# A change to a kernel

A Trainium2 kernel in Tile for eight cores. Each change is traced through the code before it is run; then its result is given, and at the end why.

## The inputs

From the reference program:

~~~python
D_MODEL = 1024
BATCH = 1
SEQ = 512
DEPTH = 1
M_HEADS = 4
M_V_WIDTH = 2 * D_MODEL
M_QK_WIDTH = D_MODEL
M_DV = M_V_WIDTH // M_HEADS
M_DK = M_QK_WIDTH // M_HEADS
M_CHUNK = 128
CONV_K = 4
A_HEADS = D_MODEL // 128
A_DH = 64
A_QK_WIDTH = A_HEADS * 2 * A_DH
A_V_WIDTH = A_HEADS * 2 * A_DH
Q_BLOCK = 128
REL_BUCKETS = 32
REL_MAX_DIST = 128
EPS = 1e-6
SPLITS = (M_QK_WIDTH, M_QK_WIDTH, M_V_WIDTH, M_V_WIDTH, M_V_WIDTH, M_HEADS, M_HEADS,
          A_QK_WIDTH, A_QK_WIDTH, A_V_WIDTH, A_V_WIDTH, D_MODEL, D_MODEL)
N_IN = 3 * M_QK_WIDTH - M_QK_WIDTH + 3 * M_V_WIDTH + 2 * M_HEADS + 2 * A_QK_WIDTH + 2 * A_V_WIDTH + 2 * D_MODEL
kernel_name = "hybrid_mlstm_diffattn_gated_block"
_drawn_inputs = setup_float32
def setup_float32(seed: int = 0) -> dict:
    key = jax.random.key(0)
    ks = jax.random.split(key, 24)
    nrm = jax.random.normal
    f32 = jnp.float32
    x = nrm(ks[0], (BATCH, SEQ, D_MODEL), f32)
    c = nrm(ks[1], (BATCH, D_MODEL), f32)
    norm_g = 1.0 + 0.05 * nrm(ks[2], (DEPTH, D_MODEL), f32)
    w_ada = 0.5 * D_MODEL ** -0.5 * nrm(ks[3], (DEPTH, D_MODEL, 3 * D_MODEL), f32)
    b_ada = 0.02 * nrm(ks[4], (DEPTH, 3 * D_MODEL), f32)
    w_in = D_MODEL ** -0.5 * nrm(ks[5], (DEPTH, D_MODEL, N_IN), f32)
    b_i = 0.1 * nrm(ks[6], (DEPTH, M_HEADS), f32)
    b_f = jnp.linspace(3.0, 6.0, M_HEADS, dtype=f32)[None] + 0.1 * nrm(ks[7], (DEPTH, M_HEADS), f32)
    b_if = jnp.concatenate([b_i, b_f], axis=-1)
    conv_w = CONV_K ** -0.5 * nrm(ks[8], (DEPTH, CONV_K, 2 * M_QK_WIDTH), f32)
    conv_b = 0.02 * nrm(ks[9], (DEPTH, 2 * M_QK_WIDTH), f32)
    mnorm_g = 1.0 + 0.05 * nrm(ks[10], (DEPTH, M_V_WIDTH), f32)
    w_proj_m = M_V_WIDTH ** -0.5 * nrm(ks[11], (DEPTH, M_V_WIDTH, D_MODEL), f32)
    lam_q1 = 0.1 * nrm(ks[12], (DEPTH, A_DH), f32)
    lam_k1 = 0.1 * nrm(ks[13], (DEPTH, A_DH), f32)
    lam_q2 = 0.1 * nrm(ks[14], (DEPTH, A_DH), f32)
    lam_k2 = 0.1 * nrm(ks[15], (DEPTH, A_DH), f32)
    anorm_g = 1.0 + 0.05 * nrm(ks[16], (DEPTH, A_V_WIDTH), f32)
    w_proj_a = A_V_WIDTH ** -0.5 * nrm(ks[17], (DEPTH, A_V_WIDTH, D_MODEL), f32)
    w_out = D_MODEL ** -0.5 * nrm(ks[18], (DEPTH, D_MODEL, D_MODEL), f32)
    rel_bias = 0.5 * nrm(ks[19], (REL_BUCKETS, A_HEADS), f32)
    final_g = 1.0 + 0.05 * nrm(ks[20], (D_MODEL,), f32)
    return {"x": x, "c": c, "norm_g": norm_g, "w_ada": w_ada, "b_ada": b_ada, "w_in": w_in,
            "b_if": b_if, "conv_w": conv_w, "conv_b": conv_b, "mnorm_g": mnorm_g, "w_proj_m": w_proj_m,
            "lam_q1": lam_q1, "lam_k1": lam_k1, "lam_q2": lam_q2, "lam_k2": lam_k2, "anorm_g": anorm_g,
            "w_proj_a": w_proj_a, "w_out": w_out, "rel_bias": rel_bias, "final_g": final_g}
def setup_float32(seed=0):
    import zlib
    import numpy as np
    out = dict(_drawn_inputs(seed))
    spreads = {}
    factors = {'norm_g': 5.159,
     'b_ada': 4.244,
     'conv_b': 186.133,
     'mnorm_g': 8.0,
     'lam_q1': 8.0,
     'lam_k1': 5.171,
     'lam_q2': 64.0,
     'lam_k2': 8.0,
     'anorm_g': 8.0,
     'rel_bias': 3.319}
    for name, (base, spread) in spreads.items():
        noise = np.random.default_rng([zlib.crc32(name.encode()), seed]).standard_normal(out[name].shape)
        drawn = base * np.exp(spread * noise) if base else spread * noise
        out[name] = __import__('jax').numpy.asarray(drawn.astype(out[name].dtype))
    for name, factor in factors.items():
        out[name] = (out[name] * factor).astype(out[name].dtype)
    return out
def setup_inputs():
    return {k: jnp.asarray(v).astype(jnp.bfloat16) for k, v in setup_float32(0).items()}
~~~

## The kernel

This version passes the check below.

~~~python
import math
import numpy as np
import concourse.bass as bass
from concourse import mybir
BF = mybir.dt.bfloat16
F32 = mybir.dt.float32
I32 = mybir.dt.int32
ALU = mybir.AluOpType
ACT = mybir.ActivationFunctionType
AX = mybir.AxisListType
GROUPS = [list(range(8))]
EPS = 1e-6
BIG = 1e30
ALL8 = ("core_a", "core_b", "hbm")
def input_shard_spec():
    return {
        "w_ada": (None, None, ALL8),
        "b_ada": (None, ALL8),
        "mnorm_g": (None, ALL8),
        "anorm_g": (None, ALL8),
        "rel_bias": (None, ALL8),
    }
def _t5_bucket(n):
    max_exact = 16
    nf = np.maximum(n, 1).astype(np.float32)
    large = max_exact + (
        np.log(nf / np.float32(max_exact)) / np.float32(math.log(128 / max_exact)) * np.float32(16)
    ).astype(np.int32)
    large = np.minimum(large, 31)
    return np.where(n < max_exact, n, large)
def _const_pack():
    import ml_dtypes
    r = np.arange(128)
    ident = (r[:, None] == r[None, :]).astype(np.float32)
    anti = (r[:, None] == 127 - r[None, :]).astype(np.float32)
    tri = (r[:, None] <= r[None, :]).astype(np.float32)
    sel = ((r[:, None] % 64) == (r[None, :] % 64)).astype(np.float32) / 1024.0
    mask = np.where(r[:, None] > r[None, :], BIG, 0.0).astype(np.float32)
    pack = np.concatenate([ident, sel, anti, tri, mask], axis=1).astype(ml_dtypes.bfloat16)
    m = np.arange(640)
    rel = 511 - m
    oh = np.zeros((33, 640), np.float32)
    buck = _t5_bucket(np.maximum(rel, 0))
    for i in range(640):
        if rel[i] >= 0:
            oh[buck[i], i] = 1.0
        else:
            oh[32, i] = 1.0
    return pack, oh.astype(ml_dtypes.bfloat16)
def kernel(tc, ins, outs):
    nc = tc.nc
    pack_np, oh_np = _const_pack()
    pack_d = nc.inline_tensor(pack_np, name="cpack")
    oh_d = nc.inline_tensor(oh_np, name="onehot")
    pid = nc.sync.partition_id()
    hd = pid // 2
    pidv = nc.vector.partition_id()
    hdv = pidv // 2
    from contextlib import ExitStack
    with ExitStack() as st:
        P = st.enter_context(tc.tile_pool(name="sb", bufs=1))
        R2 = st.enter_context(tc.tile_pool(name="rot", bufs=2))
        PS = st.enter_context(tc.tile_pool(name="ps", bufs=1, space=bass.MemoryType.PSUM))
        ET = mybir.EngineType
        st.enter_context(tc.manual_schedule(engines={ET.PE, ET.Activation, ET.DVE, ET.SP}))
        DR = st.enter_context(tc.tile_pool(name="dr", bufs=1, space=bass.MemoryType.DRAM))
        def sb(shape, dt, name, tag=None):
            return P.tile(shape, dt, name=name, **({"tag": tag} if tag else {}))
        def pa(name):
            return PS.tile([128, 512], F32, name=name, tag="a", bufs=4)
        def pb(name):
            return PS.tile([128, 512], F32, name=name, tag="b", bufs=4)
        def bfv(t, b):
            return t[:].bitcast(BF).rearrange("p (b c) -> p b c", b=b)
        V, S, G, T = nc.vector, nc.scalar, nc.gpsimd, nc.tensor
        cp = sb([128, 640], BF, "cp")
        S.dma_start(out=cp[:, 0:256], in_=pack_d[:, 0:256])
        ident = cp[:, 0:128]
        anti = cp[:, 256:384]
        maskb = cp[:, 512:640]
        prm = sb([32, 128], BF, "prm")
        S.dma_start(out=prm[0:8, :], in_=ins["c"][0].rearrange("(r p) -> r p", p=128))
        ohs = sb([33, 640], BF, "ohs")
        tabc = sb([33, 1], BF, "tabc")
        V.memset(tabc[:], -BIG)
        xs = sb([128, 512], BF, "xs")
        for h in range(2):
            nc.sync.dma_start(
                out=xs[64 * h : 64 * h + 64, :], in_=ins["x"][0][bass.ds(64 * pid, 64), 512 * h : 512 * h + 512]
            )
        ada = sb([128, 8, 384], BF, "ada", "r6")
        adv = ins["w_ada"][0].rearrange("(k p) n -> p k n", p=128)
        for q in range(4):
            nc.sync.dma_start(out=ada[:, 2 * q : 2 * q + 2, :], in_=adv[:, 2 * q : 2 * q + 2, :])
        S.dma_start(out=prm[8:16, :], in_=ins["norm_g"][0].rearrange("(r p) -> r p", p=128))
        S.dma_start(out=prm[16:19, :], in_=ins["b_ada"][0].rearrange("(r p) -> r p", p=128))
        xt = sb([128, 4, 1024], BF, "xt", "r8")
        xv = ins["x"][0].rearrange("(i p) n -> p i n", p=128)
        for i in range(4):
            nc.sync.dma_start(out=xt[:, i, :], in_=xv[:, i, :])
        warm = sb([128, 512], BF, "warm")
        V.memset(warm[:], 0.0)
        wt = sb([128, 1], F32, "wt")
        V.memset(wt[:], 0.0)
        S.activation(wt[:], wt[:], ACT.Exp)
        onesf = sb([128, 128], F32, "onesf")
        V.memset(onesf[:], 1.0)
        vext = sb([128, 4, 257], BF, "vext")
        V.memset(vext[:, :, 256:257], 1.0)
        raws = [sb([128, 515], BF, f"raw{f}") for f in range(4)]
        for f in range(4):
            V.memset(raws[f][:, 0:3], 0.0)
        zero4 = sb([128, 4], F32, "zero4")
        V.memset(zero4[:], 0.0)
        lfp = sb([128, 4], F32, "lfp")
        V.memset(lfp[:, 0:1], 0.0)
        self_ = sb([128, 128], F32, "self")
        V.tensor_copy(self_[:], cp[:, 128:256])
        def dummies(n, name):
            t = pb("warm" + name)
            for i in range(n):
                T.matmul(t[:], lhsT=warm[:, 0:128], rhs=warm[:], start=True, stop=True)
        def rsqrt(x, n, name, out=None):
            out = x if out is None else out
            y = R2.tile([128, n], F32, name="rq_y" + name, tag="rqy" + name)
            t = R2.tile([128, n], F32, name="rq_t" + name, tag="rqt" + name)
            xh = R2.tile([128, n], F32, name="rq_x" + name, tag="rqx" + name)
            V.tensor_single_scalar(y[:].bitcast(I32), x.bitcast(I32), 1, ALU.logical_shift_right)
            V.tensor_scalar(y[:].bitcast(I32), y[:].bitcast(I32), -1.0, 1597463007.0, ALU.mult, ALU.add)
            V.tensor_scalar_mul(xh[:], x, -0.5)
            for it in range(2):
                if n == 1:
                    V.tensor_scalar(t[:], y[:], y[:], xh[:], ALU.mult, ALU.mult)
                else:
                    V.tensor_mul(t[:], y[:], y[:])
                    V.tensor_mul(t[:], t[:], xh[:])
                V.scalar_tensor_tensor(out if it == 1 else y[:], t[:], 1.5, y[:], ALU.add, ALU.mult)
        def gather(out_ap, in_ap, stream, pattern, rearr=False):
            with tc.collective(replica_groups=GROUPS, shared_outs=[out_ap], sems=1, stream=stream) as cc:
                (recv,) = cc.sems
                kw = {"rearrange": pattern} if rearr else {"repeat": pattern}
                inc = cc.remote_dma_broadcast_einops(out_ap, in_ap, remote_sem=recv, **kw)
                cc.wait_inc(recv, inc, acquire=[out_ap])
        dummies(7, "0")
        p = pb("prmt")
        T.transpose(bfv(p, 1)[:, 0, 0:8], prm[0:8, :], ident[0:8, 0:8])
        cc0 = sb([128, 8], F32, "cc0")
        V.tensor_copy(cc0[:], bfv(p, 1)[:, 0, 0:8])
        th = sb([128, 8], F32, "cth")
        S.activation(th[:], cc0[:], ACT.Tanh, scale=0.5)
        ch = sb([128, 8], F32, "ch")
        V.tensor_scalar_mul(ch[:], cc0[:], 0.5)
        cact = sb([128, 8], F32, "cact")
        V.scalar_tensor_tensor(cact[:], th[:], 1.0, ch[:], ALU.add, ALU.mult)
        chl = sb([128, 8, 2], BF, "chl")
        V.tensor_copy(chl[:, :, 0], cact[:])
        V.tensor_sub(chl[:, :, 1], cact[:], chl[:, :, 0])
        j0 = R2.tile([128, 512], BF, name="jx0", tag="junk")
        xss = sb([128, 1], F32, "xss")
        S.activation(j0[:], xs[:], ACT.Square, accum_out=xss[:])
        dummies(2, "a")
        ssr = pb("ssr")
        T.matmul(ssr[:, 0:64], lhsT=xss[:].to_broadcast([128, 128]), rhs=self_[:, 0:64], start=True, stop=True)
        mpk = sb([128, 67], F32, "mpk")
        xr = sb([128, 64], F32, "xr")
        V.tensor_scalar_add(xr[:], ssr[:, 0:64], EPS)
        rsqrt(xr[:], 64, "x", mpk[:, 0:64])
        p = pb("modp")
        for q in range(4):
            for j in range(3):
                c0 = 8 * j + 2 * q
                for k in range(2 * q, 2 * q + 2):
                    T.matmul(
                        p[:, c0 : c0 + 2],
                        lhsT=ada[:, k, 128 * j : 128 * j + 128],
                        rhs=chl[:, k, :],
                        start=k == 2 * q,
                        stop=k == 2 * q + 1,
                    )
            if q < 3:
                dummies(1, f"m{q}")
        pp = pb("prmt2")
        T.transpose(bfv(pp, 1)[:, 0, 0:19], prm[0:19, :], ident[0:19, 0:19])
        pc = sb([128, 19], F32, "pc")
        V.tensor_copy(pc[:], bfv(pp, 1)[:, 0, 0:19])
        msum = sb([128, 3], F32, "msum")
        V.reduce_sum(msum[:], p[:, 0:24].rearrange("p (j q) -> p j q", j=3), axis=AX.X)
        V.tensor_add(mpk[:, 64:67], msum[:], pc[:, 16:19])
        modg = sb([128, 8, 67], F32, "modg")
        gather(modg[:], mpk[:], "mod", "R p f -> S p R f")
        rrep = modg[:, :, 0:64]
        wA = sb([128, 8, 1024], BF, "wA", "r16b")
        w_q, w_k, w_vg = wA[:, :, 0:256], wA[:, :, 256:512], wA[:, :, 512:904]
        V.tensor_copy(w_q[0:1, 0, 0:1], mpk[0:1, 64:65])
        xT = [pa(f"xT{i}") for i in range(4)]
        for i in range(4):
            for k in range(8):
                T.transpose(
                    bfv(xT[k // 2], 2)[:, k % 2, 128 * i : 128 * i + 128],
                    xt[:, i, 128 * k : 128 * k + 128],
                    ident,
                )
        dummies(3, "1")
        win = ins["w_in"][0].rearrange("(k p) n -> p k n", p=128)
        def wload(tile_ap, off, width, k0=0, k1=8):
            nc.sync.dma_start(out=tile_ap, in_=win[:, k0:k1, bass.ds(off, width)])
        for q in range(2):
            wload(w_q[:, 4 * q : 4 * q + 4, :], 256 * hd, 256, 4 * q, 4 * q + 4)
            wload(w_k[:, 4 * q : 4 * q + 4, :], 1024 + 256 * hd, 256, 4 * q, 4 * q + 4)
        nc.sync.dma_start(out=tabc[0:32, :], in_=ins["rel_bias"][:, :])
        nc.sync.dma_start(out=ohs[:], in_=oh_d[:, :])
        rrow = sb([1, 640], BF, "rrow")
        TT = sb([128, 512], BF, "TT")
        w_qa = sb([128, 8, 128], BF, "w_qa")
        wload(w_qa[:], 8200 + 128 * pid, 128)
        w_ka = sb([128, 8, 128], BF, "w_ka")
        wload(w_ka[:], 9224 + 128 * pid, 128)
        prm2 = sb([83, 128], BF, "prm2")
        nc.sync.dma_start(out=prm2[0:64, :], in_=ins["conv_w"][0].rearrange("t (r p) -> (t r) p", p=128))
        nc.sync.dma_start(out=prm2[64:80, :], in_=ins["conv_b"][0].rearrange("(r p) -> r p", p=128))
        nc.sync.dma_start(out=prm2[80:82, :], in_=ins["mnorm_g"][0].rearrange("(r p) -> r p", p=128))
        nc.sync.dma_start(out=prm2[82:83, :], in_=ins["anorm_g"][0].rearrange("(r p) -> r p", p=128))
        wload(w_vg[:, :, 0:256], 2048 + 256 * pid, 256)
        wload(w_vg[:, :, 256:384], 10248 + 128 * pid, 128)
        nc.sync.dma_start(out=w_vg[:, :, 384:392], in_=win[:, :, 8192:8200])
        bif = sb([128, 8], BF, "bif")
        nc.sync.dma_start(out=bif[:], in_=ins["b_if"][0].partition_broadcast(128))
        nc.sync.dma_start(out=cp[:, 256:640], in_=pack_d[:, 256:640])
        lams = sb([128, 4, 64], BF, "lams")
        for i, n in enumerate(("lam_q1", "lam_k1", "lam_q2", "lam_k2")):
            nc.sync.dma_start(out=lams[:, i, :], in_=ins[n][0].partition_broadcast(128))
        mod = sb([128, 24], F32, "mod")
        V.tensor_copy(mod[:].rearrange("p (r j) -> p r j", r=8), modg[:, :, 64:67])
        Acol = sb([128, 8], F32, "Acol")
        V.scalar_tensor_tensor(Acol[:], mod[:, 8:16], 1.0, pc[:, 8:16], ALU.add, ALU.mult)
        xrt = sb([128, 8, 512], F32, "xrt", "r16")
        hT = sb([128, 8, 512], BF, "hT")
        for k in range(8):
            V.tensor_mul(
                xrt[:, k, :].rearrange("p (r t) -> p r t", r=8),
                bfv(xT[k // 2], 2)[:, k % 2, :].rearrange("p (r t) -> p r t", r=8),
                rrep,
            )
            if k in (5, 7):
                V.tensor_scalar(
                    hT[:, k, :], xrt[:, k, :], Acol[:, k : k + 1], mod[:, k : k + 1], ALU.mult, ALU.add
                )
            else:
                S.activation(
                    hT[:, k, :], xrt[:, k, :], ACT.Identity, bias=mod[:, k : k + 1], scale=Acol[:, k : k + 1]
                )
        def proj_feat(w, c0, name):
            ps = pa(name)
            for k in range(8):
                T.matmul(ps[:], lhsT=w[:, k, c0 : c0 + 128], rhs=hT[:, k, :], start=k == 0, stop=k == 7)
            return ps
        def proj_tok(w, n, i, name):
            ps = pa(name)
            for k in range(8):
                T.matmul(
                    ps[:, 0:n],
                    lhsT=hT[:, k, 128 * i : 128 * i + 128],
                    rhs=w[:, k, 0:n],
                    start=k == 0,
                    stop=k == 7,
                )
            return ps
        pp = [pb(f"qk{f}") for f in range(4)]
        for k in range(8):
            for f in range(4):
                w = w_q if f < 2 else w_k
                c0 = 128 * (f % 2)
                T.matmul(pp[f][:], lhsT=w[:, k, c0 : c0 + 128], rhs=hT[:, k, :], start=k == 0, stop=k == 7)
        for f in range(4):
            (S.copy if f % 2 else V.tensor_copy)(raws[f][:, 3:515], pp[f][:])
        for c0 in (0, 320):
            p = pb("rp")
            T.matmul(p[0:1, 0:320], lhsT=tabc[:], rhs=ohs[:, c0 : c0 + 320], start=True, stop=True)
            S.copy(rrow[:, c0 : c0 + 320], p[0:1, 0:320])
        qaT = sb([128, 512], BF, "qaT")
        ps = proj_feat(w_qa, 0, "qa")
        S.mul(qaT[:], ps[:], 0.125)
        kaT = sb([128, 512], BF, "kaT")
        ps = proj_feat(w_ka, 0, "ka")
        S.copy(kaT[:], ps[:])
        p = pb("prm2t")
        T.transpose(bfv(p, 1)[:, 0, 0:83], prm2[:, :], ident[0:83, 0:83])
        p2 = sb([128, 83], F32, "p2")
        V.tensor_copy(p2[:], bfv(p, 1)[:, 0, 0:83])
        cw = sb([128, 4, 4], F32, "cw")
        cwv = p2[:, 0:64].rearrange("p (t r) -> p t r", t=4)
        V.tensor_scalar_mul(cw[:, :, 0:2], cwv[:, :, bass.ds(2 * hdv, 2)], 0.5)
        V.tensor_scalar_mul(cw[:, :, 2:4], cwv[:, :, bass.ds(2 * hdv + 8, 2)], 0.5)
        cb = sb([128, 4], F32, "cb")
        V.tensor_scalar_mul(cb[:, 0:2], p2[:, bass.ds(2 * hdv + 64, 2)], 0.5)
        V.tensor_scalar_mul(cb[:, 2:4], p2[:, bass.ds(2 * hdv + 72, 2)], 0.5)
        gcol = sb([128, 3], F32, "gcol")
        V.tensor_scalar_mul(gcol[:, 0:2], p2[:, 80:82], 0.5)
        V.tensor_scalar_mul(gcol[:, 2:3], p2[:, 82:83], 0.5 * 0.8)
        rra = rrow[:]
        nc.sync.dma_start(out=TT[:], in_=bass.AP(tensor=rra.tensor, offset=rra.offset, ap=[[640, 1], [1, 128], [1, 512]]))
        wG = sb([128, 8, 384], BF, "wG", "r6")
        wload(wG[:, :, 0:128], 11272 + 128 * pid, 128)
        w_o = sb([128, 8, 256], BF, "w_o")
        wload(w_o[:], 4096 + 256 * pid, 256)
        wload(wG[:, :, 128:256], 13320 + 128 * pid, 128)
        w_z = sb([128, 8, 256], BF, "w_z")
        wload(w_z[:], 6144 + 256 * pid, 256)
        wload(wG[:, :, 256:384], 12296 + 128 * pid, 128)
        w_pa = sb([128, 8, 1024], BF, "w_pa", "r16b")
        nc.sync.dma_start(out=w_pa[:], in_=ins["w_proj_a"][0].rearrange("(k p) n -> p k n", p=128))
        wpv = ins["w_proj_m"][0].rearrange("(r f p) n -> p f r n", f=2, p=128)
        w_pm = []
        for f in range(2):
            t = sb([128, 8, 1024], BF, f"w_pm{f}", "r16" if f == 0 else None)
            nc.sync.dma_start(out=t[:], in_=wpv[:, f])
            w_pm.append(t)
        w_out = sb([128, 8, 1024], BF, "w_out")
        nc.sync.dma_start(out=w_out[:], in_=ins["w_out"][0].rearrange("(k p) n -> p k n", p=128))
        fg = sb([128, 512], BF, "fg")
        for h in range(2):
            nc.sync.dma_start(
                out=fg[64 * h : 64 * h + 64, :],
                in_=ins["final_g"][512 * h : 512 * h + 512].partition_broadcast(64),
            )
        vas = sb([128, 4, 128], BF, "vas")
        gts = sb([128, 4, 8], F32, "gts")
        diag = sb([128, 4, 4, 128], BF, "diag", "r4")
        def vproj(i):
            ps = proj_tok(w_vg, 392, i, f"v{i}")
            V.tensor_add(gts[:, i, :], ps[:, 384:392], bif[:])
            S.copy(vext[:, i, 0:256], ps[:, 0:256])
            S.copy(vas[:, i, :], ps[:, 256:384])
            for j in range(4):
                V.tensor_scalar_mul(diag[:, i, j, :], ident, cw[:, j, i : i + 1])
        nm = sb([128, 4, 2], F32, "nm")
        ll = sb([128, 4, 2], F32, "ll")
        rl = sb([128, 4, 2], F32, "rl")
        aas, pts = {}, {}
        def logits(i):
            W = 128 * (i + 1)
            for m in range(2):
                ps = pb(f"L{i}{m}")
                T.matmul(ps[:, 0:W], lhsT=anti, rhs=TT[:, 384 - 128 * i : 512], start=True, stop=False)
                T.matmul(
                    ps[:, 0:W],
                    lhsT=qaT[64 * m : 64 * m + 64, 128 * i : 128 * i + 128],
                    rhs=kaT[64 * m : 64 * m + 64, 0:W],
                    start=False,
                    stop=True,
                )
                V.reduce_max(nm[:, i, m : m + 1], ps[:, 0:W], axis=AX.X, negate=True)
                pt = R2.tile([128, 512], BF, name=f"pt{m}", tag=f"pt{m}")
                S.activation(
                    pt[:, 0:W], ps[:, 0:W], ACT.Exp, bias=nm[:, i, m : m + 1], accum_out=ll[:, i, m : m + 1]
                )
                pts[i, m] = pt
        def combine(i):
            W = 128 * (i + 1)
            V.reciprocal(rl[:, i, :], ll[:, i, :])
            cc_ = R2.tile([128, 1], F32, name="cc_", tag="cc_")
            V.scalar_tensor_tensor(cc_[:], ll[:, i, 0:1], rl[:, i, 1:2], nlam[:], ALU.mult, ALU.mult)
            aa = sb([128, W], BF, f"aa{i}")
            V.scalar_tensor_tensor(aa[:], pts[i, 1][:, 0:W], cc_[:], pts[i, 0][:, 0:W], ALU.mult, ALU.add)
            aas[i] = aa
        aT = sb([128, 4, 4, 128], BF, "aT")
        def atrans(i):
            tp = pb(f"at{i}")
            for kb in range(i + 1):
                T.transpose(bfv(tp, 8)[:, kb, :], aas[i][:, 128 * kb : 128 * kb + 128], ident)
            S.copy(aT[:, i, 0 : i + 1, :], bfv(tp, 8)[:, 0 : i + 1, :])
        qk = []
        def conv(f):
            ps = pa(f"cv{f}")
            for j in range(4):
                T.matmul(ps[:], lhsT=diag[:, f, j, :], rhs=raws[f][:, j : j + 512], start=j == 0, stop=j == 3)
            tq = R2.tile([128, 512], BF, name="tq", tag="tq")
            S.activation(tq[:], ps[:], ACT.Tanh, bias=cb[:, f : f + 1])
            zq = R2.tile([128, 512], BF, name="zq", tag="zq")
            S.activation(zq[:], ps[:], ACT.Identity, bias=cb[:, f : f + 1])
            o = sb([128, 512], BF, f"qkc{f}")
            V.scalar_tensor_tensor(o[:], tq[:], 1.0, zq[:], ALU.add, ALU.mult)
            qk.append(o)
        nlam = sb([128, 1], F32, "nlam")
        lj = sb([128, 2, 64], F32, "lj")
        ls = sb([128, 2], F32, "ls")
        le = sb([128, 2], F32, "le")
        vproj(0)
        vproj(1)
        for i in range(2):
            V.tensor_mul(lj[:, i, :], lams[:, 2 * i, :], lams[:, 2 * i + 1, :])
        V.reduce_sum(ls[:], lj[:], axis=AX.X)
        S.activation(le[:], ls[:], ACT.Exp)
        V.scalar_tensor_tensor(nlam[:], le[:, 1:2], -(0.8 - 0.6), le[:, 0:1], ALU.add, ALU.subtract)
        logits(3)
        vproj(2)
        combine(3)
        logits(2)
        vproj(3)
        trif = sb([128, 128], F32, "trif")
        V.tensor_copy(trif[:], cp[:, 384:512])
        idf = sb([128, 128], F32, "idf")
        V.tensor_copy(idf[:], ident)
        fi = sb([128, 4], F32, "fi")
        V.tensor_copy(fi[:], gts[:, :, bass.ds(hdv + 4, 1)].rearrange("p a b -> p (a b)"))
        ii = sb([128, 4], F32, "ii")
        V.tensor_copy(ii[:], gts[:, :, bass.ds(hdv, 1)].rearrange("p a b -> p (a b)"))
        fa = sb([128, 4], F32, "fa")
        V.scalar_tensor_tensor(fa[:], fi[:], -1.0, fi[:], ALU.mult, ALU.min)
        fe = sb([128, 4], F32, "fe")
        S.activation(fe[:], fa[:], ACT.Exp)
        combine(2)
        f1 = sb([128, 4], F32, "f1")
        f2 = sb([128, 4], F32, "f2")
        fy = sb([128, 4], F32, "fy")
        V.tensor_scalar(f1[:], fe[:], 3.0, 6.0, ALU.mult, ALU.add)
        V.scalar_tensor_tensor(f2[:], fe[:], 6.0, fe[:], ALU.add, ALU.mult)
        V.tensor_mul(f1[:], f1[:], fe[:])
        V.tensor_scalar_add(f2[:], f2[:], 6.0)
        V.reciprocal(f2[:], f2[:])
        V.tensor_mul(fy[:], f1[:], f2[:])
        fx = sb([128, 4], F32, "fx")
        S.activation(fx[:], fy[:], ACT.Exp)
        conv(0)
        V.scalar_tensor_tensor(f2[:], fe[:], 1.0, fx[:], ALU.add, ALU.add)
        V.scalar_tensor_tensor(f1[:], fe[:], 1.0, fx[:], ALU.add, ALU.subtract)
        V.reciprocal(f2[:], f2[:])
        V.scalar_tensor_tensor(f1[:], f1[:], 2.0, f2[:], ALU.mult, ALU.mult)
        V.tensor_add(fy[:], fy[:], f1[:])
        lf = sb([128, 4], F32, "lf")
        V.scalar_tensor_tensor(lf[:], fi[:], 0.0, fy[:], ALU.min, ALU.subtract)
        V.tensor_tensor_scan(lfp[:, 1:4], lf[:, 0:3], zero4[:, 0:3], 0.0, ALU.add, ALU.add)
        logits(1)
        conv(1)
        p = pb("Fp")
        T.matmul(p[:, 0:4], lhsT=trif[:], rhs=lf[:], start=True, stop=False)
        T.matmul(p[:, 0:4], lhsT=onesf[:], rhs=lfp[:], start=False, stop=True)
        Fc = sb([128, 4], F32, "Fc")
        V.tensor_copy(Fc[:], p[:, 0:4])
        ac = sb([128, 4], F32, "ac")
        V.tensor_sub(ac[:], ii[:], Fc[:])
        combine(1)
        logits(0)
        conv(2)
        p = pb("arep")
        for i in range(4):
            T.matmul(
                p[:, 128 * i : 128 * i + 128],
                lhsT=ac[:, i : i + 1].to_broadcast([128, 128]),
                rhs=idf[:],
                start=True,
                stop=True,
            )
        asb = sb([128, 512], F32, "asb")
        S.copy(asb[:], p[:])
        combine(0)
        conv(3)
        M = sb([128, 512], F32, "M")
        V.tensor_tensor_scan(M[:], asb[:], asb[:], 0.0, ALU.max, ALU.max)
        Md = sb([128, 4, 128], F32, "Md")
        for i in range(4):
            V.tensor_add(Md[:, i, :], M[:, 128 * i : 128 * i + 128], maskb)
        for i in (3, 2, 1, 0):
            atrans(i)
        za = sb([128, 4, 128], BF, "za")
        ps = pa("za")
        for i in range(4):
            for k in range(8):
                T.matmul(
                    ps[:, 128 * i : 128 * i + 128],
                    lhsT=hT[:, k, 128 * i : 128 * i + 128],
                    rhs=wG[:, k, 0:128],
                    start=k == 0,
                    stop=k == 7,
                )
        tz = sb([128, 512], BF, "tza")
        S.activation(tz[:], ps[:], ACT.Tanh, scale=0.5)
        V.scalar_tensor_tensor(za[:].rearrange("p a b -> p (a b)"), tz[:], 1.0, ps[:], ALU.add, ALU.mult)
        ao = pb("ao")
        for i in range(4):
            for kb in range(i + 1):
                T.matmul(
                    ao[:, 128 * i : 128 * i + 128], lhsT=aT[:, i, kb, :], rhs=vas[:, kb, :], start=kb == 0, stop=kb == i
                )
        Pm = []
        def score(j):
            W = 512 - 128 * j
            E = R2.tile([128, 512], BF, name="E", tag="E")
            S.activation(E[:, 0:128], Md[:, j, :], ACT.Exp, bias=ac[:, j : j + 1], scale=-1.0)
            if W > 128:
                S.activation(E[:, 128:W], M[:, 128 * (j + 1) : 512], ACT.Exp, bias=ac[:, j : j + 1], scale=-1.0)
            ps = pa(f"S{j}")
            for kk in range(2):
                T.matmul(
                    ps[:, 0:W],
                    lhsT=qk[2 + kk][:, 128 * j : 128 * j + 128],
                    rhs=qk[kk][:, 128 * j : 512],
                    start=kk == 0,
                    stop=kk == 1,
                )
            o = sb([128, W], BF, f"P{j}")
            V.scalar_tensor_tensor(o[:], ps[:, 0:W], 1.0 / 16, E[:, 0:W], ALU.mult, ALU.mult)
            Pm.append(o)
        to = sb([128, 4, 256], BF, "to")
        def oproj(i):
            ps = proj_tok(w_o, 256, i, f"o{i}")
            S.activation(to[:, i, :], ps[:, 0:256], ACT.Tanh, scale=0.5)
        hr = [sb([128, 8, 64], BF, f"hr{f}") for f in range(3)]
        hown = [sb([128, 8, 64], BF, f"hown{f}") for f in range(3)]
        def share(f, src, dst, name):
            gather(dst[:], src[:], name, "R P S F -> S P R F", rearr=True)
        score(0)
        oss = sb([128, 4], F32, "oss")
        for i in range(4):
            jk = R2.tile([128, 128], BF, name="jk2", tag="junk")
            S.activation(jk[:], ao[:, 128 * i : 128 * i + 128], ACT.Square, accum_out=oss[:, i : i + 1])
        oproj(0)
        score(1)
        r1 = rl[:, :, 0]
        r2 = sb([128, 4], F32, "r2")
        V.tensor_mul(r2[:], r1, r1)
        V.scalar_tensor_tensor(r2[:], oss[:], 1.0 / 128, r2[:], ALU.mult, ALU.mult)
        V.tensor_scalar_add(r2[:], r2[:], EPS)
        rsqrt(r2[:], 4, "s")
        V.tensor_mul(r2[:], r2[:], r1)
        wa = sb([128, 4, 128], BF, "wa")
        for i in range(4):
            V.scalar_tensor_tensor(
                wa[:, i, :], ao[:, 128 * i : 128 * i + 128], r2[:, i : i + 1], za[:, i, :], ALU.mult, ALU.mult
            )
        oproj(1)
        score(2)
        oproj(2)
        score(3)
        tp = pb("hat")
        for i in range(4):
            T.transpose(bfv(tp, 8)[:, i, :], wa[:, i, :], ident)
        S.mul(hown[2][:].rearrange("p r t -> p (r t)"), tp[:].bitcast(BF)[:, 0:512], gcol[:, 2:3])
        share(2, hown[2], hr[2], "h2")
        oproj(3)
        p = pb("mcol")
        for i in range(4):
            T.matmul(p[:, i : i + 1], lhsT=M[0:1, 128 * i : 128 * i + 128], rhs=onesf[0:1, 0:1], start=True, stop=True)
        mc = sb([128, 4], F32, "mc")
        V.tensor_add(mc[:], p[:, 0:4], Fc[:])
        em = sb([128, 4], F32, "em")
        S.activation(em[:], mc[:], ACT.Exp, scale=-1.0)
        up = sb([128, 4, 256], BF, "up")
        uss = sb([128, 4], F32, "uss")
        dn = sb([128, 4], F32, "dn")
        for i in range(4):
            ps = pa(f"n{i}")
            for j in range(i + 1):
                T.matmul(
                    ps[:, 0:257],
                    lhsT=Pm[j][:, 128 * (i - j) : 128 * (i - j) + 128],
                    rhs=vext[:, j, :],
                    start=j == 0,
                    stop=j == i,
                )
            V.scalar_tensor_tensor(up[:, i, :], to[:, i, :], 1.0, ps[:, 0:256], ALU.add, ALU.mult)
            V.tensor_scalar(dn[:, i : i + 1], ps[:, 256:257], -1.0, em[:, i : i + 1], ALU.mult, ALU.max)
            V.tensor_max(dn[:, i : i + 1], dn[:, i : i + 1], ps[:, 256:257])
            jk = R2.tile([128, 256], BF, name="jk", tag="junk")
            S.activation(jk[:], up[:, i, :], ACT.Square, accum_out=uss[:, i : i + 1])
        ssg = sb([128, 8, 4], F32, "ssg")
        gather(ssg[:], uss[:], "ss", "R p f -> S p R f")
        rden = sb([128, 4], F32, "rden")
        V.reciprocal(rden[:], dn[:])
        rd2 = sb([128, 4], F32, "rd2")
        V.tensor_mul(rd2[:], rden[:], rden[:])
        tgr = [sb([128, 8, 64], BF, f"tgr{n}") for n in "am"]
        def gate(n, c0):
            ps = proj_feat(wG, c0, "g" + "am"[n])
            t = sb([128, 8, 64], BF, "tg" + "am"[n])
            S.activation(t[:].rearrange("p r t -> p (r t)"), ps[:], ACT.Tanh, scale=0.5)
            share(0, t, tgr[n], "g" + "am"[n])
        tgt = [sb([128, 512], BF, f"tgt{n}") for n in "am"]
        def gate_rows(n):
            tp = pb("gt" + "am"[n])
            for h in range(2):
                for j in range(4):
                    T.transpose(
                        tp[:].bitcast(BF)[64 * h : 64 * h + 64, 128 * j : 128 * j + 128],
                        tgr[n][:, 4 * h + j, :],
                        ident,
                    )
            S.copy(tgt[n][:], tp[:].bitcast(BF)[:, 0:512])
        zs = sb([128, 4, 256], BF, "zs")
        def zproj(i):
            ps = proj_tok(w_z, 256, i, f"z{i}")
            tz = R2.tile([128, 256], BF, name="tz", tag="tz")
            S.activation(tz[:], ps[:, 0:256], ACT.Tanh, scale=0.5)
            V.scalar_tensor_tensor(zs[:, i, :], tz[:], 1.0, ps[:, 0:256], ALU.add, ALU.mult)
        gate(0, 128)
        for i in range(4):
            zproj(i)
        sst = sb([128, 4], F32, "sst")
        V.tensor_add(
            sst[:],
            ssg[:, bass.ds(2 * hdv, 1), :].rearrange("p a b -> p (a b)"),
            ssg[:, bass.ds(2 * hdv + 1, 1), :].rearrange("p a b -> p (a b)"),
        )
        sc = sb([128, 4], F32, "sc")
        V.scalar_tensor_tensor(sc[:], sst[:], 1.0 / 512, rd2[:], ALU.mult, ALU.mult)
        V.tensor_scalar_add(sc[:], sc[:], 4 * EPS)
        rsqrt(sc[:], 4, "s")
        V.tensor_mul(sc[:], sc[:], rden[:])
        wm = sb([128, 4, 256], BF, "wm")
        for i in range(4):
            V.scalar_tensor_tensor(wm[:, i, :], up[:, i, :], sc[:, i : i + 1], zs[:, i, :], ALU.mult, ALU.mult)
        gate(1, 256)
        gate_rows(0)
        for f in range(2):
            tp = pb(f"hmt{f}")
            for i in range(4):
                T.transpose(bfv(tp, 8)[:, i, :], wm[:, i, 128 * f : 128 * f + 128], ident)
            S.mul(hown[f][:].rearrange("p r t -> p (r t)"), tp[:].bitcast(BF)[:, 0:512], gcol[:, f : f + 1])
            share(f, hown[f], hr[f], f"h{f}")
        gb = sb([128, 8], BF, "gb")
        V.tensor_scalar_mul(gb[:], mod[:, 16:24], 0.5)
        grep = sb([128, 512], F32, "grep")
        p = pb("grp")
        for h in range(2):
            for j in range(4):
                T.matmul(
                    p[64 * h : 64 * h + 64, 128 * j : 128 * j + 128],
                    lhsT=gb[:, 4 * h + j : 4 * h + j + 1].to_broadcast([128, 64]),
                    rhs=ident,
                    start=True,
                    stop=True,
                )
        S.copy(grep[:], p[:])
        def tok_mm(ps, lhs, w, start, stop):
            for r in range(8):
                for h in range(2):
                    T.matmul(
                        ps[64 * h : 64 * h + 64, :],
                        lhsT=lhs(r),
                        rhs=w[:, r, 512 * h : 512 * h + 512],
                        start=start and r == 0,
                        stop=stop and r == 7,
                        skip_group_check=True,
                    )
        psa = pa("psa")
        tok_mm(psa, lambda r: hr[2][:, r, :], w_pa, True, True)
        y12 = sb([128, 2, 512], F32, "y12", "r4")
        V.scalar_tensor_tensor(y12[:, 0, :], tgt[0][:], 1.0, psa[:], ALU.add, ALU.mult)
        gate_rows(1)
        psm = pa("psm")
        for f in range(2):
            tok_mm(psm, lambda r: hr[f][:, r, :], w_pm[f], f == 0, f == 1)
        yb = sb([128, 512], BF, "yb")
        yT = sb([128, 4, 128], BF, "yT")
        tp = pb("yTp")
        for c in range(2):
            sl = slice(256 * c, 256 * c + 256)
            V.scalar_tensor_tensor(y12[:, 1, sl], tgt[1][:, sl], 1.0, psm[:, sl], ALU.add, ALU.mult)
            V.tensor_add(yb[:, sl], y12[:, 0, sl], y12[:, 1, sl])
            for j in (2 * c, 2 * c + 1):
                T.transpose(bfv(tp, 8)[:, j, :], yb[:, 128 * j : 128 * j + 128], ident)
            S.copy(yT[:, 2 * c : 2 * c + 2, :], bfv(tp, 8)[:, 2 * c : 2 * c + 2, :])
        ops = pa("ops")
        for n, r in enumerate((0, 1, 4, 5, 2, 3, 6, 7)):
            for h in range(2):
                T.matmul(
                    ops[64 * h : 64 * h + 64, :],
                    lhsT=yT[:, r % 4, 64 * (r // 4) : 64 * (r // 4) + 64],
                    rhs=w_out[:, r, 512 * h : 512 * h + 512],
                    start=n == 0,
                    stop=n == 7,
                    skip_group_check=True,
                )
        of = sb([128, 512], F32, "of")
        V.tensor_mul(of[:], ops[:], grep[:])
        V.tensor_add(of[:], of[:], xs[:])
        jk = R2.tile([128, 512], BF, name="jk3", tag="junk")
        fss = sb([128, 1], F32, "fss")
        S.activation(jk[:], of[:], ACT.Square, accum_out=fss[:])
        p = pb("fssp")
        T.matmul(p[:, 0:1], lhsT=self_[:], rhs=fss[:], start=True, stop=True)
        fr = sb([128, 1], F32, "fr")
        V.tensor_scalar_add(fr[:], p[:, 0:1], EPS)
        rsqrt(fr[:], 1, "f")
        oo = sb([128, 512], BF, "oo")
        V.scalar_tensor_tensor(oo[:], of[:], fr[:], fg[:], ALU.mult, ALU.mult)
        ogt = sb([128, 4, 1024], BF, "og", "r8")
        og = ogt[:].rearrange("p a (b n) -> p (a b) n", b=2)
        gather(og, oo[:], "out", "R p f -> S p R f")
        ov = outs[0][0].rearrange("(r t) n -> t r n", t=64)
        for h in range(2):
            nc.sync.dma_start(out=ov[:, :, 512 * h : 512 * h + 512], in_=og[64 * h : 64 * h + 64, :, :])
~~~

## The check

Each version is built for the chip and then run in the instruction-level simulator with its race detector on. The run must end, and the outputs must be finite and agree with the reference within bounds. A version can fail by a data race, a semaphore race, a deadlock, NaN or inf, wrong values, a read of memory that it has not written, or a refusal by the build. The simulator fills memory that was never written with NaN and refuses most reads of bytes that still belong to an earlier tile. Tile gives a tile its slot at its first write; tiles of one tag take their slots in the order in which the code first writes them, while other ready work may be reordered; a deadlock over slots is found when the kernel is built.

## Change 1, to the kernel above

~~~diff
--- before.py
+++ after.py
@@ -207,14 +207,6 @@
         for q in range(2):
             wload(w_q[:, 4 * q : 4 * q + 4, :], 256 * hd, 256, 4 * q, 4 * q + 4)
             wload(w_k[:, 4 * q : 4 * q + 4, :], 1024 + 256 * hd, 256, 4 * q, 4 * q + 4)
-        nc.sync.dma_start(out=tabc[0:32, :], in_=ins["rel_bias"][:, :])
-        nc.sync.dma_start(out=ohs[:], in_=oh_d[:, :])
-        rrow = sb([1, 640], BF, "rrow")
-        TT = sb([128, 512], BF, "TT")
-        w_qa = sb([128, 8, 128], BF, "w_qa")
-        wload(w_qa[:], 8200 + 128 * pid, 128)
-        w_ka = sb([128, 8, 128], BF, "w_ka")
-        wload(w_ka[:], 9224 + 128 * pid, 128)
         prm2 = sb([83, 128], BF, "prm2")
         nc.sync.dma_start(out=prm2[0:64, :], in_=ins["conv_w"][0].rearrange("t (r p) -> (t r) p", p=128))
         nc.sync.dma_start(out=prm2[64:80, :], in_=ins["conv_b"][0].rearrange("(r p) -> r p", p=128))
@@ -226,6 +218,14 @@
         bif = sb([128, 8], BF, "bif")
         nc.sync.dma_start(out=bif[:], in_=ins["b_if"][0].partition_broadcast(128))
         nc.sync.dma_start(out=cp[:, 256:640], in_=pack_d[:, 256:640])
+        nc.sync.dma_start(out=tabc[0:32, :], in_=ins["rel_bias"][:, :])
+        nc.sync.dma_start(out=ohs[:], in_=oh_d[:, :])
+        rrow = sb([1, 640], BF, "rrow")
+        TT = sb([128, 512], BF, "TT")
+        w_qa = sb([128, 8, 128], BF, "w_qa")
+        wload(w_qa[:], 8200 + 128 * pid, 128)
+        w_ka = sb([128, 8, 128], BF, "w_ka")
+        wload(w_ka[:], 9224 + 128 * pid, 128)
         lams = sb([128, 4, 64], BF, "lams")
         for i, n in enumerate(("lam_q1", "lam_k1", "lam_q2", "lam_k2")):
             nc.sync.dma_start(out=lams[:, i, :], in_=ins[n][0].partition_broadcast(128))
@@ -273,16 +273,6 @@
                 T.matmul(pp[f][:], lhsT=w[:, k, c0 : c0 + 128], rhs=hT[:, k, :], start=k == 0, stop=k == 7)
         for f in range(4):
             (S.copy if f % 2 else V.tensor_copy)(raws[f][:, 3:515], pp[f][:])
-        for c0 in (0, 320):
-            p = pb("rp")
-            T.matmul(p[0:1, 0:320], lhsT=tabc[:], rhs=ohs[:, c0 : c0 + 320], start=True, stop=True)
-            S.copy(rrow[:, c0 : c0 + 320], p[0:1, 0:320])
-        qaT = sb([128, 512], BF, "qaT")
-        ps = proj_feat(w_qa, 0, "qa")
-        S.mul(qaT[:], ps[:], 0.125)
-        kaT = sb([128, 512], BF, "kaT")
-        ps = proj_feat(w_ka, 0, "ka")
-        S.copy(kaT[:], ps[:])
         p = pb("prm2t")
         T.transpose(bfv(p, 1)[:, 0, 0:83], prm2[:, :], ident[0:83, 0:83])
         p2 = sb([128, 83], F32, "p2")
@@ -331,8 +321,6 @@
             V.tensor_add(gts[:, i, :], ps[:, 384:392], bif[:])
             S.copy(vext[:, i, 0:256], ps[:, 0:256])
             S.copy(vas[:, i, :], ps[:, 256:384])
-            for j in range(4):
-                V.tensor_scalar_mul(diag[:, i, j, :], ident, cw[:, j, i : i + 1])
         nm = sb([128, 4, 2], F32, "nm")
         ll = sb([128, 4, 2], F32, "ll")
         rl = sb([128, 4, 2], F32, "rl")
@@ -385,22 +373,14 @@
         lj = sb([128, 2, 64], F32, "lj")
         ls = sb([128, 2], F32, "ls")
         le = sb([128, 2], F32, "le")
-        vproj(0)
-        vproj(1)
-        for i in range(2):
-            V.tensor_mul(lj[:, i, :], lams[:, 2 * i, :], lams[:, 2 * i + 1, :])
-        V.reduce_sum(ls[:], lj[:], axis=AX.X)
-        S.activation(le[:], ls[:], ACT.Exp)
-        V.scalar_tensor_tensor(nlam[:], le[:, 1:2], -(0.8 - 0.6), le[:, 0:1], ALU.add, ALU.subtract)
-        logits(3)
-        vproj(2)
-        combine(3)
-        logits(2)
-        vproj(3)
         trif = sb([128, 128], F32, "trif")
         V.tensor_copy(trif[:], cp[:, 384:512])
         idf = sb([128, 128], F32, "idf")
         V.tensor_copy(idf[:], ident)
+        for i in range(4):
+            vproj(i)
+            for j in range(4):
+                V.tensor_scalar_mul(diag[:, i, j, :], ident, cw[:, j, i : i + 1])
         fi = sb([128, 4], F32, "fi")
         V.tensor_copy(fi[:], gts[:, :, bass.ds(hdv + 4, 1)].rearrange("p a b -> p (a b)"))
         ii = sb([128, 4], F32, "ii")
@@ -409,7 +389,9 @@
         V.scalar_tensor_tensor(fa[:], fi[:], -1.0, fi[:], ALU.mult, ALU.min)
         fe = sb([128, 4], F32, "fe")
         S.activation(fe[:], fa[:], ACT.Exp)
-        combine(2)
+        for i in range(2):
+            V.tensor_mul(lj[:, i, :], lams[:, 2 * i, :], lams[:, 2 * i + 1, :])
+        V.reduce_sum(ls[:], lj[:], axis=AX.X)
         f1 = sb([128, 4], F32, "f1")
         f2 = sb([128, 4], F32, "f2")
         fy = sb([128, 4], F32, "fy")
@@ -421,7 +403,7 @@
         V.tensor_mul(fy[:], f1[:], f2[:])
         fx = sb([128, 4], F32, "fx")
         S.activation(fx[:], fy[:], ACT.Exp)
-        conv(0)
+        S.activation(le[:], ls[:], ACT.Exp)
         V.scalar_tensor_tensor(f2[:], fe[:], 1.0, fx[:], ALU.add, ALU.add)
         V.scalar_tensor_tensor(f1[:], fe[:], 1.0, fx[:], ALU.add, ALU.subtract)
         V.reciprocal(f2[:], f2[:])
@@ -430,8 +412,18 @@
         lf = sb([128, 4], F32, "lf")
         V.scalar_tensor_tensor(lf[:], fi[:], 0.0, fy[:], ALU.min, ALU.subtract)
         V.tensor_tensor_scan(lfp[:, 1:4], lf[:, 0:3], zero4[:, 0:3], 0.0, ALU.add, ALU.add)
-        logits(1)
-        conv(1)
+        V.scalar_tensor_tensor(nlam[:], le[:, 1:2], -(0.8 - 0.6), le[:, 0:1], ALU.add, ALU.subtract)
+        for c0 in (0, 320):
+            p = pb("rp")
+            T.matmul(p[0:1, 0:320], lhsT=tabc[:], rhs=ohs[:, c0 : c0 + 320], start=True, stop=True)
+            S.copy(rrow[:, c0 : c0 + 320], p[0:1, 0:320])
+        qaT = sb([128, 512], BF, "qaT")
+        ps = proj_feat(w_qa, 0, "qa")
+        S.mul(qaT[:], ps[:], 0.125)
+        kaT = sb([128, 512], BF, "kaT")
+        ps = proj_feat(w_ka, 0, "ka")
+        S.copy(kaT[:], ps[:])
+        conv(0)
         p = pb("Fp")
         T.matmul(p[:, 0:4], lhsT=trif[:], rhs=lf[:], start=True, stop=False)
         T.matmul(p[:, 0:4], lhsT=onesf[:], rhs=lfp[:], start=False, stop=True)
@@ -439,9 +431,8 @@
         V.tensor_copy(Fc[:], p[:, 0:4])
         ac = sb([128, 4], F32, "ac")
         V.tensor_sub(ac[:], ii[:], Fc[:])
-        combine(1)
-        logits(0)
-        conv(2)
+        logits(3)
+        conv(1)
         p = pb("arep")
         for i in range(4):
             T.matmul(
@@ -453,15 +444,22 @@
             )
         asb = sb([128, 512], F32, "asb")
         S.copy(asb[:], p[:])
-        combine(0)
-        conv(3)
+        combine(3)
+        logits(2)
+        conv(2)
         M = sb([128, 512], F32, "M")
         V.tensor_tensor_scan(M[:], asb[:], asb[:], 0.0, ALU.max, ALU.max)
         Md = sb([128, 4, 128], F32, "Md")
         for i in range(4):
-            V.tensor_add(Md[:, i, :], M[:, 128 * i : 128 * i + 128], maskb)
-        for i in (3, 2, 1, 0):
-            atrans(i)
+            G.tensor_add(Md[:, i, :], M[:, 128 * i : 128 * i + 128], maskb)
+        combine(2)
+        logits(1)
+        conv(3)
+        combine(1)
+        logits(0)
+        atrans(3)
+        atrans(2)
+        combine(0)
         za = sb([128, 4, 128], BF, "za")
         ps = pa("za")
         for i in range(4):
@@ -476,6 +474,8 @@
         tz = sb([128, 512], BF, "tza")
         S.activation(tz[:], ps[:], ACT.Tanh, scale=0.5)
         V.scalar_tensor_tensor(za[:].rearrange("p a b -> p (a b)"), tz[:], 1.0, ps[:], ALU.add, ALU.mult)
+        atrans(1)
+        atrans(0)
         ao = pb("ao")
         for i in range(4):
             for kb in range(i + 1):
@@ -532,12 +532,12 @@
         score(2)
         oproj(2)
         score(3)
+        oproj(3)
         tp = pb("hat")
         for i in range(4):
             T.transpose(bfv(tp, 8)[:, i, :], wa[:, i, :], ident)
         S.mul(hown[2][:].rearrange("p r t -> p (r t)"), tp[:].bitcast(BF)[:, 0:512], gcol[:, 2:3])
         share(2, hown[2], hr[2], "h2")
-        oproj(3)
         p = pb("mcol")
         for i in range(4):
             T.matmul(p[:, i : i + 1], lhsT=M[0:1, 128 * i : 128 * i + 128], rhs=onesf[0:1, 0:1], start=True, stop=True)
~~~

### Trace

1. The hunks in order.
 - SP loads: `tabc[0:32, :]`, `ohs`, `w_qa` and `w_ka` move behind the `cp[:, 256:640]` load, and the `sb` calls for `rrow` and `TT` move with them.
 - The loop `for c0 in (0, 320)` that writes `rrow` (PSUM tag b), and the `qaT` and `kaT` projections (tag a), leave their place after the `raws` copies.
 - `vproj` loses its `diag` loop. The early `vproj`, `logits`, `combine` and `nlam` sequence is removed. `trif` and `idf` come first, then a loop of `vproj(i)` with the `diag` writes.
 - The `lj`/`ls` products move behind `fe`, the `le` activation behind `fx`, and `nlam` behind the `lfp` scan.
 - The `rrow` loop, `qaT`, `kaT` and `conv(0)` now follow `nlam`.
 - `logits`, `conv` and `combine` are re-interleaved (tags pt0, pt1, tq, zq, a, b).
 - The `Md` additions go from VectorE to GpSimd.
 - `atrans(3)` and `atrans(2)` precede `za`, while 1 and 0 follow it. `oproj(3)` moves in front of the `hat` transposes.

2. SP loads. `V.memset(tabc[:], -BIG)` still precedes the load of rows 0 to 31, so row 32 keeps -1e30. The new readers of `tabc`, `ohs`, `w_qa` and `w_ka` all stand later in the code than the loads. Every one of these bytes has a writer before its first read.

3. Removed `rrow` loop: who reads `rrow`, and where does that reader stand now? The loop wrote `S.copy(rrow[:, c0 : c0 + 320], p[0:1, 0:320])`, with trip c0 = 0 covering columns 0 to 319 and trip c0 = 320 covering 320 to 639. The reader is `nc.sync.dma_start(out=TT[:], in_=bass.AP(tensor=rra.tensor, offset=rra.offset, ap=[[640, 1], [1, 128], [1, 512]]))`, located after `gcol` and directly before `wG`. Its last element is 127 + 511 = 638, so it needs both trips.

4. Does the diff move that DMA as well? The hunk at old line 273 begins at new line 273 and takes 16 lines to 6, an offset of -10. The next hunk goes from old 331 to new 321, the same offset. The lines between are therefore unchanged, and the `TT` DMA with `rra = rrow[:]` lies among them. No later hunk contains a `TT` load.

5. The order in the code after the change is then: `rrow` is declared, the `TT` DMA reads it, and much later, behind `nlam`, the two `S.copy` lines write it. Could an earlier line have written `rrow`? The name occurs only in the `sb` call, the two copies and `rra`; no memset exists, and tag `rrow` is its own. So the first access is the read, with no writer in front of it. Dependencies follow the traced accesses, so the later copies stand as write-after-read behind the DMA; nothing can make the DMA wait for them. SP is also in `manual_schedule`, and the DMA precedes the weight loads in its order.

6. What does the DMA read? All 639 elements in use have no earlier write in this kernel. Because a slot comes with the first write, the tile does not even hold one when this read is traced. The read of never-written bytes does not depend on the schedule. If it went through, `TT` would carry NaN to `rhs=TT[:, 384 - 128 * i : 512]` in `logits(3)`, which is later than the read itself.

7. `vproj` and `diag`. `cw` is written before the loop, and `diag[:, i, j, :]` for i = 0, 1, 2, 3 is finished before `conv(0)`, which reads `diag[:, 0, j, :]`. Tag r4 passes to `y12` only after all `conv` calls. `trif` reads `cp[:, 384:512]`, loaded earlier. `fi` reads `gts` after all four `vproj` writes. This group closes.

8. `le` and `nlam`. `ls` is reduced from `lj` before `S.activation(le[:], ls[:], ACT.Exp)`, and `nlam` reads `le` later. The first `combine(3)` comes after `nlam`. Closed.

9. Slots of pt0 and pt1, two each. `logits(3)` takes slot 0, and `combine(3)` reads it before `logits(2)` takes slot 1. `combine(2)` precedes `logits(1)`, which takes slot 0 again, and `combine(1)` precedes `logits(0)` in slot 1. Every reuse follows the reader of the old tile in the same queue orders, so no cycle arises. Tag b behaves likewise: each `L` tile is consumed by VectorE and ScalarE before four further tiles are asked for. Tag a runs v0 to v3, qa, ka, cv0 to cv3, za, each with its reader placed directly behind it.

10. Tag r16b: `w_pa` waits on SP for the last reader of `wA`, now `vproj(3)`. The loads `vproj` needs (`w_vg`, `bif`, `hT` sources) all precede that wait on SP. The moved `w_qa` and `w_ka` do too, so SP order makes no cycle here.

11. `G.tensor_add(Md[:, i, :], M[...], maskb)`: all three operands are in SBUF, which matters because the Trainium skill's PSUM page denies GpSimd any PSUM access. `M` is written by the scan on VectorE and `Md` is read by ScalarE in `score`; both are tile accesses whose semaphores are generated. Each trip writes its own 128 columns and reads no Pool output, so the skill's warning about GpSimd cores reading one another's partitions does not apply.

12. `atrans(2)` and `atrans(3)` read `aas[2]` and `aas[3]`, made by `combine(2)` and `combine(3)`; `atrans(0)` follows `combine(0)`; `ao` follows all four. `oproj(3)` before `hat` writes `to[:, 3, :]`, read only later. These close.

13. Weighing: one fault remains, the `TT` DMA that reads `rrow` ahead of both copies. It is certain on every schedule and is met before any NaN can reach an output. A stop at build over the missing slot is a lesser possibility that the printed lines do not settle. The forecast is a refused read of memory never written.

Verdict before the run: it reads memory that it has not written, or goes out of bounds (chance of passing: 2 in 100).

### Result

The version read memory that it had not written, or went out of bounds.

~~~text
concourse.bass_interp.WorkerFailure: Worker process crashed during simulation: 1 (exit code 1), 2 (exit code 1), 3 (exit code 1), 4 (exit code 1), 5 (exit code 1), 6 (exit code 1), 7 (exit code 1), 8 (exit code 1)
Worker 1 raised RuntimeError: Attempt to read data for sbuf tensor rrow_303 (id: 42) accessed memory that's uninitialized
(The other workers' errors are in this exception's `raised`, and on stderr.)
~~~

## Trying a fix

Steps 3 to 6 found this fault: the uninitialized `rrow_303` (id 42) in the message is the `rrow` row read by the `TT` load ahead of both `S.copy` writes. All eight workers stop; only worker 1's text is printed. The load must follow the moved loop.

~~~diff
--- before.py
+++ after.py
@@ -288,6 +288,4 @@
         V.tensor_scalar_mul(gcol[:, 0:2], p2[:, 80:82], 0.5)
         V.tensor_scalar_mul(gcol[:, 2:3], p2[:, 82:83], 0.5 * 0.8)
-        rra = rrow[:]
-        nc.sync.dma_start(out=TT[:], in_=bass.AP(tensor=rra.tensor, offset=rra.offset, ap=[[640, 1], [1, 128], [1, 512]]))
         wG = sb([128, 8, 384], BF, "wG", "r6")
         wload(wG[:, :, 0:128], 11272 + 128 * pid, 128)
@@ -418,4 +416,6 @@
             T.matmul(p[0:1, 0:320], lhsT=tabc[:], rhs=ohs[:, c0 : c0 + 320], start=True, stop=True)
             S.copy(rrow[:, c0 : c0 + 320], p[0:1, 0:320])
+        rra = rrow[:]
+        nc.sync.dma_start(out=TT[:], in_=bass.AP(tensor=rra.tensor, offset=rra.offset, ap=[[640, 1], [1, 128], [1, 512]]))
         qaT = sb([128, 512], BF, "qaT")
         ps = proj_feat(w_qa, 0, "qa")
~~~

Both trips now fill all 640 columns before the load reads 0 to 638, and `logits(3)` still follows it. On SP the load now stands behind `fg`; the weight loads before it wait at most for `vproj(3)`, which needs no `TT`, so no cycle arises. No tile or byte is added. The remaining risk is a second fault, such as in the GpSimd additions, which the first stop hid. Chance of passing: 90 in 100.

The patched version passed the check.

The run confirms that with the `TT` load behind both copies the kernel passes, with no second fault showing; the patched version was not run on a chip. The patch cures the fault. It gives up the load's early place: on SP it now stands behind the weight loads, including the `w_pa` load that waits for `vproj(3)`. By the code, moving the `rrow` loop back before the load should also serve, though that was not run, and it takes back that part of the change.

## Why change 1 failed

The deciding rule is that Tile orders dependent accesses to the same bytes as the code lists them: a write listed after a read can only wait for that read and never supplies its data. The simulator's check for memory never written reports it. Before the change, the loop stood ahead of the DMA, a true read-after-write dependency.

A chip would be harmed too (not run): the DMA would take whatever bytes lie in that slot, and `TT` enters every `logits` sum as the bias, through the first of its two matmuls.

The trace in hindsight. The forecast was right, by the right cause. Step 5 decided it, and step 4's offset of -10, which the hunk at old line 273 leaves and the next header still shows, proves that the DMA did not move. Both steps hold.

Step 6's remark that the tile "does not even hold one" (a slot) rested on the first-write rule, not on a run. The result settles the open doubt of step 13: the build did not stop, because the workers crashed during simulation. The trace named no second fault, and the patched version passed without one.

To carry over. When a change moves the block that fills a staging tile, find every reader of that tile, including a DMA through a hand-built `bass.AP` under an alias such as `rra`, and check that it still comes, in code order, after the writes that fill the bytes it reads.
